# A change to a kernel

A Trainium2 kernel in raw Bass. Each change is traced through the code before it is run; then its result is given, and at the end why.

## The inputs

From the reference program:

~~~python
D_MODEL = 1024
BATCH = 1
SEQ = 2048
DEPTH = 2
DEC_BATCH = 1
DEC_SEQ = 32
PAST_LEN = 512
CHUNK = 64
EPS = 1e-6
H_A = 4
DK_A = 64
DV_A = 128
GATE_RANK_A = 16
GATE_NORM_A = 16.0
W_A = H_A * DV_A
H_B = 8
KVH_B = 2
G_B = H_B // KVH_B
HD_B = 64
W_B = H_B * HD_B
WINDOW = 128
WINDOW_CHUNKS = WINDOW // CHUNK
N_BUCKETS = 32
MAX_DISTANCE = 128
D_INNER_C = 2 * D_MODEL
P_C = 64
H_C = D_INNER_C // P_C
G_C = 4
HPG_C = H_C // G_C
N_C = 128
CONV_W = 4
CONV_DIM = D_INNER_C + 2 * G_C * N_C
N_AB = (DEPTH + 1) // 2
N_CL = DEPTH // 2
SPLIT_AB = (H_A * DK_A, H_A * DK_A, W_A, GATE_RANK_A, W_A, W_B, KVH_B * HD_B, KVH_B * HD_B, W_B)
D_IN_AB = 2 * H_A * DK_A + 2 * W_A + GATE_RANK_A + 2 * W_B + 2 * KVH_B * HD_B
SPLIT_C = (D_INNER_C, CONV_DIM, H_C)
D_IN_C = D_INNER_C + CONV_DIM + H_C
kernel_name = 'hybrid_gla_swa_ssd_stream_step'
F32 = jnp.float32
_drawn_inputs = setup_inputs
def setup_inputs(seed: int = 0) -> dict:
    key = jax.random.key(seed)
    ks = jax.random.split(key, 32)
    def nrm(i, shape, scale):
        return jax.random.normal(ks[i], shape, F32) * scale
    win_rows = min(WINDOW, PAST_LEN)
    dt0 = jnp.exp(jax.random.uniform(ks[20], (N_CL, H_C), F32) * (math.log(0.1) - math.log(0.001)) + math.log(0.001))
    dt_bias = dt0 + jnp.log(-jnp.expm1(-dt0))
    return {
        'x_prompt': nrm(0, (BATCH, SEQ, D_MODEL), 1.0),
        'x_sample': nrm(1, (DEC_BATCH, DEC_SEQ, D_MODEL), 1.0),
        'cache_swa_k': nrm(2, (N_AB, DEC_BATCH, win_rows, KVH_B, HD_B), 1.0),
        'cache_swa_v': nrm(3, (N_AB, DEC_BATCH, win_rows, KVH_B, HD_B), 1.0),
        'state_gla': nrm(4, (N_AB, DEC_BATCH, H_A, DK_A, DV_A), 0.5),
        'state_ssd': nrm(5, (N_CL, DEC_BATCH, H_C, P_C, N_C), 0.5),
        'state_conv': nrm(6, (N_CL, DEC_BATCH, CONV_W - 1, CONV_DIM), 1.0),
        'rms_g': 1.0 + nrm(7, (DEPTH, D_MODEL), 0.02),
        'w_in_ab': nrm(8, (N_AB, D_MODEL, D_IN_AB), D_MODEL ** -0.5),
        'w_gate_up_a': nrm(9, (N_AB, GATE_RANK_A, H_A * DK_A), GATE_RANK_A ** -0.5),
        'b_gate_a': nrm(10, (N_AB, H_A * DK_A), 0.1),
        'g_out_a': 1.0 + nrm(11, (N_AB, DV_A), 0.02),
        'g_q_b': 1.0 + nrm(12, (N_AB, HD_B), 0.02),
        'g_k_b': 1.0 + nrm(13, (N_AB, HD_B), 0.02),
        'sink_b': nrm(14, (N_AB, H_B), 0.5),
        'rel_bias': nrm(15, (N_BUCKETS, H_B), 0.5),
        'w_out_ab': nrm(16, (N_AB, W_A + W_B, D_MODEL), (W_A + W_B) ** -0.5),
        'w_in_c': nrm(17, (N_CL, D_MODEL, D_IN_C), D_MODEL ** -0.5),
        'conv_w_c': nrm(18, (N_CL, CONV_W, CONV_DIM), CONV_W ** -0.5),
        'conv_b_c': nrm(19, (N_CL, CONV_DIM), 0.02),
        'dt_bias_c': dt_bias,
        'a_log_c': jnp.log(jax.random.uniform(ks[21], (N_CL, H_C), F32, 1.0, 16.0)),
        'd_skip_c': 1.0 + nrm(22, (N_CL, H_C), 0.1),
        'g_y_c': 1.0 + nrm(23, (N_CL, D_INNER_C), 0.02),
        'w_out_c': nrm(24, (N_CL, D_INNER_C, D_MODEL), D_INNER_C ** -0.5),
    }
def setup_inputs(seed=0):
    import zlib
    import numpy as np
    out = dict(_drawn_inputs(seed))
    spreads = {}
    factors = {'g_out_a': 4.422, 'g_q_b': 8.0, 'g_k_b': 2.836, 'sink_b': 8.0, 'g_y_c': 4.055}
    for name, (base, spread) in spreads.items():
        noise = np.random.default_rng([zlib.crc32(name.encode()), seed]).standard_normal(out[name].shape)
        drawn = base * np.exp(spread * noise) if base else spread * noise
        out[name] = jnp.asarray(drawn.astype(out[name].dtype))
    for name, factor in factors.items():
        out[name] = (out[name] * factor).astype(out[name].dtype)
    return out
~~~

## The kernel

This version passes the check below. Parts that the changes do not touch are left out, as marked.

~~~python
from contextlib import ExitStack
import numpy as np
import concourse.bass as bass
from concourse import mybir
ALU = mybir.AluOpType
ACT = mybir.ActivationFunctionType
AX = mybir.AxisListType
F32 = mybir.dt.float32
U32 = mybir.dt.uint32
F32R = mybir.dt.float32r
P = 128
DM = 1024
KT = DM // P
SEQ, DEC = 2048, 32
NT = 1 + SEQ // P
EPS = 1e-6
HA, DK, DV, RANK = 4, 64, 128, 16
HB, KVH, HD = 8, 2, 64
NBUCK, WIN = 32, 128
GC, HPG, PC, NC, HC = 4, 8, 64, 128, 32
DI = 2048
GW = DI // GC
# ... lines 23 to 70 left out
def bc(ap, n):
    a, b = ap.shape
    return ap.unsqueeze(2).to_broadcast([a, b, n])
def two_views(nc, stack, raw, low, shape):
    with ExitStack() as first:
        r = first.enter_context(nc.sbuf_tensor(raw, shape, F32))
    return r, stack.enter_context(nc.sbuf_tensor(low, shape, F32R))
# ... lines 78 to 90 left out
def program(nc, a, o):
    ctx = ExitStack()
    with ctx:
        psum = [ctx.enter_context(nc.psum_tensor(f"bank{i}", [P, 512], F32)) for i in range(8)]
        def sb(name, shape, stack=ctx):
            return stack.enter_context(nc.sbuf_tensor(name, shape, F32))
        c = {}
        c["ident"] = sb("ident", [P, P])
# ... lines 99 to 142 left out
def setup(nc, a, c, d, w, psum):
    with ExitStack() as ctx:
        def sb(name, shape):
            return ctx.enter_context(nc.sbuf_tensor(name, shape, F32))
# ... lines 147 to 229 left out
                nc.tensor.transpose(psum[k][:, 0:n], src[:, :], c["ident"][0:n, 0:n]).then_inc(s["cols_full"], 1)
    return s
class Tile:
    def __init__(self, t, odd=0):
        self.t, self.fixed = t, isinstance(t, int)
        self.buf = (t if self.fixed else odd) % 2
        self.sample = self.fixed and t == 0
        self.R = DEC if self.sample else P
        self.nth2 = t + 2 - self.buf
# ... lines 239 to 248 left out
def since(eng, sem, x, back, n=1):
    if not x.fixed or x.t >= back:
        eng.wait_ge(sem, n * (x.t - back + 1))
def layer_gla(nc, a, o, c, d, w, psum):
    with ExitStack() as ctx:
        def sb(name, shape, dtype=F32):
            return ctx.enter_context(nc.sbuf_tensor(name, shape, dtype))
# ... lines 256 to 276 left out
        oh, ol = sb("oa_high", [P, 4, P], F32R), sb("oa_low", [P, 4, P], F32R)
        st = sb("st", [P, 64])
        S = [sb("S_sample", [P, 2, DV]), sb("S_prompt", [P, 2, DV])]
# ... lines 280 to 481 left out
        def _(dve):
# ... lines 483 to 567 left out
            def gated(x):
# ... lines 569 to 573 left out
                z3 = zt[0:R, :].rearrange("p (h v) -> p h v", h=HA)
# ... lines 575 to 613 left out
        def _(pe):
            M, T = nc.tensor.matmul, nc.tensor.transpose
# ... lines 616 to 656 left out
            def gate_low(x):
                pe.wait_ge(s["vg_copied"], x.t + 1)
                since(pe, s["b_scal"], x, 1)
                T(B_G[0:RANK, 0:x.R], vg[x.buf][0:x.R, 512 + 256:512 + A_VG], c["ident"][0:x.R, 0:x.R]).then_inc(s["glt_full"], 1)
# ... lines 661 to 728 left out
def layer_swa(nc, a, o, c, d, w, psum):
    with ExitStack() as ctx:
        def sb(name, shape, dtype=F32):
            return ctx.enter_context(nc.sbuf_tensor(name, shape, dtype))
# ... lines 733 to 739 left out
        oh, ol = sb("oT_high", [P, KT, P], F32R), sb("oT_low", [P, KT, P], F32R)
# ... lines 741 to 746 left out
        zb = [sb(f"zb{i}", [P, HB * HD]) for i in range(2)]
        qn = sb("qn", [P, HB * HD])
        qT = sb("qT", [P, HB // 2, P])
        sqk = sb("sqk", [P, P])
        kdup = sb("kdup", [P, KVH, 2, HD])
        kz = sb("kz", [P, KVH, 2, 2 * P])
        vcur = sb("vcur", [P, KVH * HD])
        vprev = sb("vprev", [P, KVH * HD])
        sc = sb("sc", [P, HB, 2 * P])
        pT = sb("pT", [P, 2, 4, P])
        st = sb("st_b", [P, 64])
        st2 = sb("st2", [P, 64])
        st3 = sb("st3", [P, 32])
        dtw = sb("dtw", [HC, 3, P])
        dtac = sb("dtac", [HC, 2, P])
# ... lines 762 to 779 stand in the diff
            wo = a["w_out_ab"][0].rearrange("(k p) n -> k p n", p=P)
            def weights(k):
                sp.wait_ge(s["w_low"], k + 1)
# ... lines 783 to 799 left out
            def store_x1(x):
                sp.wait_ge(s["x1_made"], x.t + 1)
                sp.dma_start(d["x1"][x.t][0:x.R, :], x1[0:x.R, :]).then_inc(s["x1_out"], 16)
            def store_h1(x):
                t, R = x.t, x.R
                sp.wait_ge(s["h2_half"], 2 * t + 2)
                for dst, src in ((d["h1h"], h1h), (d["h1l"], h1l)):
                    sp.dma_start(dst[t].rearrange("p (k r) -> p k r", k=KT)[:, :, 0:R], src[:, :, 0:R].bitcast(F32)).then_inc(s["hT_out"], 16)
            def store_dt(x):
# ... lines 809 to 811 left out
                sp.wait_ge(s["dtok_made"], t + 1)
                sp.dma_start(d["dtok"][t][0:R, :], dtok[0:R, :]).then_inc(s["dt_out"], 16)
            def start(x, n):
# ... lines 815 to 818 left out
                sp.dma_start(vprev[:, :], a["cache_swa_v"][0, 0].rearrange("r k e -> r (k e)")).then_inc(s["kcache_in"], 16)
# ... lines 820 to 833 left out
                sp.dma_start(o["swa_v_sample"][0, 0].rearrange("r k e -> r (k e)"), vcur[0:DEC, :]).then_inc(s["fin_out"], 16)
# ... lines 835 to 862 left out
            sp.dma_start(o["swa_v_prompt"][0, 0].rearrange("r k e -> r (k e)"), vcur[:, :]).then_inc(s["fin_out"], 16)
# ... lines 864 to 868 left out
        def _(pool):
            nc.gpsimd.memset(kz[:, :, :, :], 0.0).then_inc(s["init0"], 1)
            nc.gpsimd.memset(vcur[:, :], 0.0).then_inc(s["init0"], 1)
            pool.wait_ge(s["bias_in"], 32)
            nc.gpsimd.tensor_tensor(bias[:, :, :], bias[:, :, :],
                                    band.unsqueeze(1).to_broadcast([P, HB, 2 * P]), ALU.add).then_inc(s["bias_made"], 1)
# ... lines 875 to 878 left out
            def shift(t):
# ... lines 880 to 886 left out
                pool.wait_ge(s["pv_full"], 2 * t + 2)
                pool.sem_inc(s["pool_step"], 1)
                nc.gpsimd.tensor_copy(vprev[:, :], vcur[:, :]).then_inc(s["kv_shifted"], 1)
# ... lines 890 to 893 left out
        def _(act):
            A = nc.scalar.activation
            cq, cp, cn, cdt = (Chain(act, y) for y in (s["act_q"], s["act_p"], s["act_n"], s["act_dt"]))
            def weights_high(k):
                if k < KT:
                    act.wait_ge(c["wb_in"][k], 32)
                    A(wh[:, k, :], raw[:, k, :], ACT.Copy, scale=c["vec"][:, V_RMS0 + k:V_RMS0 + k + 1]).then_inc(s["w_high"], 1)
                else:
                    act.wait_ge(wo_in[k - KT], 16)
                    A(vh[:, k - KT, :], raw[:, k - KT, :], ACT.Copy).then_inc(s["w_high"], 1)
            def softmax(x, half):
# ... lines 905 to 908 left out
                for h in range(4 * half, 4 * half + 4):
                    ins = A(sc[0:R, h, 0:nk], sc[0:R, h, 0:nk], ACT.Exp, bias=st2[0:R, 8 + h:9 + h],
# ... lines 911 to 916 left out
            def weights_turned(x, half):
                R = x.R
                act.wait_ge(s["pt_full"], 2 * x.t + half + 1)
                if half == 0:
                    since(act, s["pv_full"], x, 1, 2)
                else:
# ... lines 923 to 932 stand in the diff
                for k in range(KT):
                    A(xh[:, k, :], xr[:, k, :], ACT.Copy, scale=c["vec"][:, V_RMS1 + k:V_RMS1 + k + 1]).then_inc(c["x_high"], 1)
            def x1_squares(x):
                R = x.R
                cn.tile(x.t)
                act.wait_ge(s["x1_made"], x.t + 1)
                since(act, s["dt_full"], x, 1)
                since(act, s["h2_half"], x, 1, 2)
                A(xn[0:R, :], x1[0:R, :], ACT.Square, accum_out=st2[0:R, 48:49]).then_inc(s["x1_sq"], 1)
                act.wait_ge(s["x1_var"], x.t + 1)
                cn(A(st2[0:R, 50:51], st2[0:R, 49:50], ACT.Ln))
                A(st2[0:R, 51:52], st2[0:R, 50:51], ACT.Exp, scale=-0.5).then_inc(s["x1_ln"], 1)
            def x1_normed(x):
                R = x.R
                act.wait_ge(s["x1_rstd"], x.t + 1)
                A(xn[0:R, :], x1[0:R, :], ACT.Copy, scale=st2[0:R, 53:54]).then_inc(s["xn2_made"], 1)
            def x1_high(x):
                since(act, s["hT_out"], x, 1, 32)
# ... lines 951 to 960 stand in the diff
                act.wait_ge(s["dt_full"], t + 1)
                A(dtw[:, 0, 0:R], B_DT[0:HC, 0:R], ACT.Abs, bias=c["dtb"][:, 0:1]).then_inc(s["dt_abs"], 1)
                act.wait_ge(s["dt_abs"], t + 1)
                cdt(A(dtw[:, 1, 0:R], dtw[:, 0, 0:R], ACT.Exp, scale=-1.0))
                A(dtw[:, 1, 0:R], dtw[:, 1, 0:R], ACT.Ln, bias=1.0).then_inc(s["dt_ln"], 1)
            def squares(x):
# ... lines 967 to 972 left out
                A(qn[0:R, :], B_QB[0:R, :], ACT.Square).then_inc(s["qb_sq"], 1)
                act.wait_ge(s["qb_var"], t + 1)
                cq(A(st[0:R, 34:44], st[0:R, 24:34], ACT.Ln))
                A(st[0:R, 44:54], st[0:R, 34:44], ACT.Exp, scale=-0.5).then_inc(s["qb_ln"], 1)
# ... lines 977 to 983 stand in the diff
                R = x.R
                since(act, s["kv_shifted"], x, 1, 2)
                if not x.sample:
                    act.wait_ge(s["fin_out"], 32)
                A(vcur[0:R, :], kvin[0:R, P:2 * P], ACT.Copy).then_inc(s["v_copied"], 1)
                act.wait_ge(s["ktr_full"], x.t + 1)
                kp = B_KT[:, 0:KVH * P].rearrange("p (j r) -> p j r", j=KVH)
                A(kz[0:HD, :, 0, P:P + R], kp[0:HD, :, 0:R], ACT.Copy)
                A(kz[HD:P, :, 1, P:P + R], kp[HD:P, :, 0:R], ACT.Copy).then_inc(s["kz_made"], 1)
            def start(x, n):
# ... lines 994 to 999 left out
                A(kz[HD:P, :, 1, 0:P], B_KT[HD:P, 0:KVH * P].rearrange("p (j r) -> p j r", j=KVH), ACT.Copy).then_inc(s["kcache_kept"], 1)
# ... lines 1001 to 1005 left out
            def step(x, n, m):
                first = x.fixed and x.t == 0
                before = None if first else Tile(x.t - 1, 1 - x.buf)
# ... lines 1009 to 1012 left out
                    x1_normed(before)
                softmax(x, 1)
# ... lines 1015 to 1026 stand in the diff
                softmax(x, 0)
# ... lines 1028 to 1038 stand in the diff
                quarters(x)
                x1_high(x)
                time_step(x)
            tiles(start, step, end, act)
        @block.vector
        def _(dve):
            V = nc.vector
            cq, ck, cm, cd, cn, cdt = (Chain(dve, y) for y in (
# ... lines 1047 to 1058 left out
            def scores(x):
# ... lines 1060 to 1069 left out
                for b in range(4):
                    dve.wait_ge(s["sc_full"], 4 * t + 2 * (b // 2) + 2)
                    h = 4 * (b // 2) + b % 2
                    V.tensor_tensor(sc[0:R, h:h + 3:2, 0:nk],
                                    B_SC[b][0:R, :].rearrange("p (f k) -> p f k", f=2)[:, :, 0:nk],
                                    bias[0:R, h:h + 3:2, 0:nk], ALU.add).then_inc(s["sc_added"], 1)
                dve.wait_ge(s["sc_added"], 4 * t + 4)
                cm(V.tensor_reduce(st3[0:R, 16:24], sc[0:R, :, 0:nk], AX.X, ALU.max))
                cm(V.tensor_tensor(st3[0:R, 16:24], st3[0:R, 16:24], c["sink"][0:R, :], ALU.max))
                V.tensor_tensor(st2[0:R, 32:40], c["sink"][0:R, :], st3[0:R, 16:24], ALU.subtract)
                V.tensor_scalar(st2[0:R, 8:16], st3[0:R, 16:24], -1.0, None, ALU.mult).then_inc(s["mx_made"], 1)
            def window_sums(x):
                R = x.R
                cd.tile(x.t)
                dve.wait_ge(s["p_made"], 2 * x.t + 2)
                cd(V.tensor_tensor(st3[0:R, 24:32], st2[0:R, 16:24], st2[0:R, 24:32], ALU.add))
# ... lines 1086 to 1092 stand in the diff
                if half == 0:
                    since(dve, s["pv_full"], x, 1, 2)
                else:
                    dve.wait_ge(s["pv_full"], 2 * x.t + 1)
# ... lines 1097 to 1110 stand in the diff
                    dve.wait_ge(c["x_high"], k + 1)
                    V.scalar_tensor_tensor(xl[:, k, :], xr[:, k, :], c["vec"][:, V_RMS1 + k:V_RMS1 + k + 1],
                                           xh[:, k, :].bitcast(F32), ALU.mult, ALU.subtract).then_inc(c["x_low"], 1)
            def residual(x):
                R = x.R
                dve.wait_ge(s["x1_in"], 16 * x.t + 16)
                for n in range(2):
                    dve.wait_ge(s["out_full"], 2 * x.t + n + 1)
                    ins = V.tensor_tensor(x1[0:R, 512 * n:512 * n + 512], x1[0:R, 512 * n:512 * n + 512],
                                          B_OUT[n][0:R, :], ALU.add)
                ins.then_inc(s["x1_made"], 1)
            def variance_x1(x):
                R = x.R
                dve.wait_ge(s["x1_sq"], x.t + 1)
                V.tensor_scalar(st2[0:R, 49:50], st2[0:R, 48:49], 1.0 / DM, EPS, ALU.mult, ALU.add).then_inc(s["x1_var"], 1)
            def norm_x1(x):
                R = x.R
                cn.tile(x.t)
                dve.wait_ge(s["x1_ln"], x.t + 1)
                newton(cn, st2[0:R, 51:52], st2[0:R, 49:50], st2[0:R, 52:53], st2[0:R, 53:54]).then_inc(s["x1_rstd"], 1)
            def turned_x1(x):
                t, R = x.t, x.R
                for k in range(2):
                    if k == 0:
                        since(dve, s["h2_half"], x, 1, 2)
                    dve.wait_ge(s["h2_full"], 2 * t + k + 1)
                    V.tensor_copy(h1T[:, 4 * k:4 * k + 4, 0:R],
                                  B_H2[k][:, :].rearrange("p (k r) -> p k r", k=4)[:, :, 0:R]).then_inc(s["h2_copied"], 1)
            def x1_low(x):
                t, R = x.t, x.R
                since(dve, s["hT_out"], x, 1, 32)
                for k in range(2):
                    dve.wait_ge(s["h2_high"], 2 * t + k + 1)
                    V.tensor_tensor(h1l[:, 4 * k:4 * k + 4, 0:R], h1T[:, 4 * k:4 * k + 4, 0:R],
                                    h1h[:, 4 * k:4 * k + 4, 0:R].bitcast(F32), ALU.subtract).then_inc(s["h2_half"], 1)
            def time_step(x):
                t, R = x.t, x.R
                cdt.tile(t)
                dve.wait_ge(s["dt_abs"], t + 1)
                cdt(V.tensor_scalar(dtw[:, 2, 0:R], B_DT[0:HC, 0:R], c["dtb"][:, 0:1], 0.0, ALU.add, ALU.max))
                dve.wait_ge(s["dt_ln"], t + 1)
                since(dve, s["dt_out"], x, 1, 32)
                cdt(V.tensor_tensor(dtac[:, 0, 0:R], dtw[:, 2, 0:R], dtw[:, 1, 0:R], ALU.add))
                cdt(V.tensor_scalar(dtw[:, 2, 0:R], dtac[:, 0, 0:R], c["acol"][:, 0:1], None, ALU.mult))
                V.tensor_tensor_scan(dtac[:, 1, 0:R], c["ones"][0:HC, 0:R], dtw[:, 2, 0:R], 0.0, ALU.mult, ALU.add).then_inc(s["dtac_made"], 1)
            def time_step_tok(x):
                R = x.R
                dve.wait_ge(s["dttr_full"], x.t + 1)
                V.tensor_copy(dtok[0:R, :].rearrange("p (g e h) -> p e g h", g=GC, e=2),
                              B_DTT[0:R, P:P + 2 * HC].rearrange("p (e g h) -> p e g h", e=2, g=GC)).then_inc(s["dtok_made"], 1)
            def variances(x):
# ... lines 1162 to 1168 left out
                V.tensor_scalar(st[0:R, 32:34], st2[0:R, 40:42], 1.0 / HD, EPS, ALU.mult, ALU.add).then_inc(s["qb_var"], 1)
            def window_in(x):
# ... lines 1171 to 1174 left out
                V.tensor_tensor(qn[0:R, :].rearrange("p (h e) -> p h e", h=HB),
                                B_QB[0:R, :].rearrange("p (h e) -> p h e", h=HB),
                                bc(st3[0:R, 0:8], HD), ALU.mult).then_inc(s["qn_made"], 1)
# ... lines 1178 to 1188 left out
            def window_gate(x):
                R = x.R
                dve.wait_ge(s["zb_tanh"], x.t + 1)
                zt = zb[x.buf][0:R, :]
                V.scalar_tensor_tensor(zt, zt, 1.0, B_ZB[0:R, :], ALU.add, ALU.mult).then_inc(s["zb_made"], 1)
            def queries_turned(x):
                dve.wait_ge(s["qtr_full"], x.t + 1)
                since(dve, s["sc_full"], x, 1, 4)
                V.tensor_scalar(qT[:, :, 0:x.R], B_QT[:, :].rearrange("p (k r) -> p k r", k=4)[:, :, 0:x.R],
                                c["vec"][:, V_GQ:V_GQ + 1], None, ALU.mult).then_inc(s["qT_made"], 1)
            def start(x, n):
                V.tensor_reduce(fold[:, :], c["ident"][:, :].rearrange("p (j h) -> p h j", h=HC), AX.X, ALU.add).then_inc(s["fold_made"], 1)
# ... lines 1201 to 1208 left out
            def step(x, n, m):
                first = x.fixed and x.t == 0
                before = None if first else Tile(x.t - 1, 1 - x.buf)
# ... lines 1212 to 1218 left out
                window_sums(x)
                weights_turned(x, 0)
                variances(n)
# ... lines 1222 to 1235 stand in the diff
                scores(x)
                variance_x1(before)
                norm_x1(before)
                window_sums(x)
# ... lines 1240 to 1251 stand in the diff
                norm_x1(x)
                turned_x1(x)
                x1_low(x)
                time_step(x)
                time_step_tok(x)
            tiles(start, step, end, dve)
        @block.tensor
        def _(pe):
            M, T = nc.tensor.matmul, nc.tensor.transpose
# ... lines 1261 to 1269 left out
            def queries(x):
                pe.wait_ge(s["h_in"], 32 * x.t + 32)
                since(pe, s["qT_made"], x, 1)
                project(B_QB[0:x.R, :], x, 0, s["qb_full"])
            def gate(x, lo=0, hi=KT):
                if lo == 0:
                    since(pe, s["zb_made"], x, 1)
                project(B_ZB[0:x.R, :], x, 512, s["zb_full"], lo, hi)
            def scores(x):
                R, nk = x.R, P + x.R
# ... lines 1280 to 1286 stand in the diff
                            out = B_SC[2 * j + e][0:R, 2 * P * (pr % 2):2 * P * (pr % 2) + nk]
                            ins = M(out, qT[lo:hi, pr, 0:R], kz[lo:hi, j, e, 0:nk], start=True, stop=True)
                    ins.then_inc(s["sc_full"], 2)
            def turn_weights(x, half):
                R = x.R
                pe.wait_ge(s["p_made"], 2 * x.t + half + 1)
                pe.wait_ge(s["sc_added"], 4 * x.t + 4)
                for kt in range(2):
                    n = P if kt == 0 else R
                    for h in range(4):
                        ins = T(B_PT[2 * half + kt][0:n, h * P:h * P + R], sc[0:R, 4 * half + h, kt * P:kt * P + n], c["ident"][0:R, 0:R])
                ins.then_inc(s["pt_full"], 1)
            def weighted(x, half):
                R = x.R
# ... lines 1301 to 1310 stand in the diff
                    if x.sample:
                        pe.wait_ge(s["w_low"], KT + k + 1)
                    for p, (y, wt) in enumerate(((oh, vh), (oh, vl), (ol, vh))):
                        ins = M(B_OUT[n][0:x.R, :], y[:, k, 0:x.R], wt[:, k, 512 * n:512 * n + 512],
                                start=(k == 0 and p == 0), stop=(k == KT - 1 and p == 2))
                return ins
            def output_start(x, n, lo, hi):
# ... lines 1318 to 1337 stand in the diff
                for k in range(KT):
                    ins = T(B_H2[k // 4][:, (k % 4) * P:(k % 4) * P + R], xn[0:R, k * P:(k + 1) * P], c["ident"][0:R, 0:R])
                    if k % 4 == 3:
                        ins.then_inc(s["h2_full"], 1)
            def steps_in(x):
                t, R = x.t, x.R
# ... lines 1344 to 1349 stand in the diff
                ins.then_inc(s["dtq_full"], 1)
            def steps_sum(x):
                pe.wait_ge(s["dtq_copied"], x.t + 1)
                if x.sample:
                    pe.wait_ge(s["fold_made"], 1)
                M(B_DT[0:HC, 0:x.R], fold[:, :], dtq[:, 0:x.R], start=True, stop=True).then_inc(s["dt_full"], 1)
            def time_step(x):
                R = x.R
                pe.wait_ge(s["init0"], 2)
                pe.wait_ge(s["dtac_made"], x.t + 1)
                for e in range(2):
                    ins = T(B_DTT[0:R, P + e * HC:P + (e + 1) * HC], dtac[:, e, 0:R], c["ident"][0:HC, 0:HC])
                ins.then_inc(s["dttr_full"], 1)
# ... lines 1363 to 1383 left out
            def step(x, n, m):
                first = x.fixed and x.t == 0
                before = None if first else Tile(x.t - 1, 1 - x.buf)
# ... lines 1387 to 1389 left out
                turn_weights(x, 0)
                if before is not None:
# ... lines 1392 to 1429 stand in the diff
                time_step(x)
            tiles(start, step, end, pe)
    return s
def layer_c(nc, a, o, c, d, region, wc, psum):
    with ExitStack() as ctx:
        def sb(name, shape, dtype=F32):
            return ctx.enter_context(nc.sbuf_tensor(name, shape, dtype))
        xh, xl, _, zr = c_weights(region)
        zl = region[1][:, 2 * KT * CG:].rearrange("p (k n) -> p k n", k=KT)
        zh = sb("wz_high", [P, KT, GW], F32R)
# ... lines 1440 to 1447 left out
        ed = sb("ed", [P, HPG, P])
        cbm = sb("cbm", [P, P])
        bt = sb("b_tok", [P, P])
        xdt = sb("xdt", [P, GW])
# ... lines 1452 to 1454 left out
        yb = sb("yb", [P, GW])
# ... lines 1456 to 1463 left out
        s = names(nc, "c", """zw_high zw_low h_in0 h_in1 ac_in s0_in
            act_norm dve_conv dve_y dve_w dve_norm pool_chain pool_step tail_set
            uj_full uj_made conv0_made conv_made x_tanh xc_made z_full z_tanh zs_made
            ed_made e_made xtr_full bt_made cb_full cbm_made m_made xdt_made xd_made xw_made eac_made
            inter_full inter_used intra_full intra_used sup_full st_new
            yb_made y_sq y_var y_ln y_rstd yn_made ytr_full yT_made y_out
# ... lines 1470 to 1476 stand in the diff
            def __init__(self, g, v, odd, first, par):
                self.g, self.v, self.first, self.par = g, v, first, par
# ... lines 1479 to 1504 left out
        def done(eng, sem, x, n=1):
            if x is not None:
                eng.wait_ge(sem, n * (x.u + 1))
# ... lines 1508 to 1621 left out
        def _(act):
# ... lines 1623 to 1629 left out
            def channels(h):
                v = h.v
                act.wait_ge(s["tail_set"], v + 1)
                if h.first:
                    for n, i in enumerate(h.slots):
                        act.wait_ge(s["uj_full"], 3 * v + n + 1)
                        A(ub[:, i, 3:3 + DEC], B_U[n % 2][:, 0:DEC], ACT.Copy)
                        A(ub[:, i, UP:UW], B_U[n % 2][:, DEC:DEC + 2 * P], ACT.Copy).then_inc(s["uj_made"], 1)
                else:
                    act.wait_ge(s["uj_full"], 3 * v + 2)
                    A(ub[:, h.lo:h.lo + 2, UP:UW], B_U[0][:, :].rearrange("p (j r) -> p j r", j=2), ACT.Copy).then_inc(s["uj_made"], 2)
                    act.wait_ge(s["uj_full"], 3 * v + 3)
                    A(ub[:, h.lo + 2, UP:UW], B_U[1][:, 0:2 * P], ACT.Copy).then_inc(s["uj_made"], 1)
# ... lines 1643 to 1656 left out
            def norm_sum(x):
                done(act, s["yb_made"], x)
                A(yn[0:x.R, :], yb[0:x.R, :], ACT.Square, accum_out=st[0:x.R, 0:1]).then_inc(s["y_sq"], 1)
            def norm(x):
# ... lines 1661 to 1666 left out
                A(yn[0:R, :], yb[0:R, :], ACT.Copy, scale=st[0:R, 5:6]).then_inc(s["yn_made"], 1)
                act.preload_act_table_set("exp_and_others")
            def weights_high(g):
                act.wait_ge(c["wx_in"], 48 * (g + 1))
                act.wait_ge(s["uj_full"], 48 * g)
                for k in range(KT):
                    A(xh[:, k, :], xr[:, k, :], ACT.Copy, scale=rms(k)).then_inc(c["x_high"], 1)
            def gate_weights_high(g):
                for k in range(KT):
                    if k % 4 == 0:
                        act.wait_ge(c[f"wz_in{k // 4}"], 16 * (g + 1))
                    A(zh[:, k, :], zr[:, k, :], ACT.Copy, scale=rms(k)).then_inc(s["zw_high"], 1)
# ... lines 1679 to 1686 left out
            def step(cur, nxt, prv):
# ... lines 1688 to 1698 left out
                A(ed[0:R, :, 0:R], ed[0:R, :, 0:R], ACT.Exp).then_inc(s["e_made"], 1)
# ... lines 1700 to 1719 left out
        def _(dve):
# ... lines 1721 to 1739 left out
            def taps(h, which):
# ... lines 1741 to 1743 left out
                for tap in which:
                    for i in h.slots:
                        ct = slot_ct(h.g, i)
                        y = acc[h.par][:, i, h.c0:AW]
                        ins = V.scalar_tensor_tensor(y, ub[:, i, h.c0 + tap:AW + tap], c["convw"][:, tap * CT + ct:tap * CT + ct + 1],
                                                     y, ALU.mult, ALU.add)
# ... lines 1750 to 1753 left out
            def activated(h):
                dve.wait_ge(s["x_tanh"], h.v + 1)
                y = acc[h.par][:, h.lo:h.lo + 3, h.c0:AW]
                V.scalar_tensor_tensor(y, th[:, :, h.c0:AW], 1.0, y, ALU.add, ALU.mult).then_inc(s["xc_made"], 1)
# ... lines 1758 to 1770 stand in the diff
            def norm(x):
                R = x.R
                cn.tile(x.u)
# ... lines 1774 to 1776 left out
                V.scalar_tensor_tensor(st[0:R, 5:6], st[0:R, 4:5], 1.5, st[0:R, 3:4], ALU.add, ALU.mult).then_inc(s["y_rstd"], 1)
            def variance(x):
                done(dve, s["y_sq"], x)
                V.tensor_scalar(st[0:x.R, 1:2], st[0:x.R, 0:1], 1.0 / GW, 4.0 * EPS, ALU.mult, ALU.add).then_inc(s["y_var"], 1)
            def turned(x, before):
# ... lines 1782 to 1784 left out
                V.tensor_tensor(yT[:, :, 0:R], B_YT[:, :].rearrange("p (k r) -> p k r", k=4)[:, :, 0:R],
                                bc(c["vec"][:, V_GY + 4 * g:V_GY + 4 * g + 4], R), ALU.mult).then_inc(s["yT_made"], 1)
            def gate(x):
                done(dve, s["z_tanh"], x)
                z = zs[x.buf][0:x.R, :]
                V.scalar_tensor_tensor(z, z, 1.0, B_Z[0:x.R, :], ALU.add, ALU.mult).then_inc(s["zs_made"], 1)
            def scan(x, before, nxt):
# ... lines 1792 to 1794 left out
                V.tensor_tensor(heads(xdt[0:R, :]), heads(B_XT[0:R, :]), bc(dtk[0:R, 0:HPG], PC), ALU.mult).then_inc(s["xdt_made"], 1)
                done(dve, s["cb_full"], x)
                V.tensor_copy(bt[0:R, :], B_CB[0:R, 0:P]).then_inc(s["bt_made"], 1)
                V.tensor_tensor(cbm[0:R, 0:R], B_CB[0:R, P:P + R], c["causal"][0:R, 0:R], ALU.mult).then_inc(s["cbm_made"], 1)
                done(dve, s["e_made"], x)
                done(dve, s["xdt_made"], x)
                V.tensor_tensor(heads(xw[0:R, :]), heads(xdt[0:R, :]), bc(ed[0:R, :, R - 1], PC), ALU.mult).then_inc(s["xw_made"], 1)
# ... lines 1802 to 1807 left out
                V.tensor_tensor(heads(xd[0:R, :]), heads(B_XT[0:R, :]), bc(c["dskip"][0:R, g * HPG:(g + 1) * HPG], PC), ALU.mult).then_inc(s["xd_made"], 1)
# ... lines 1809 to 1811 left out
                V.tensor_tensor(heads(yb[0:R, :]), heads(B_INTER[0:R, :]), bc(eac[0:R, :], PC), ALU.mult).then_inc(s["inter_used"], 1)
# ... lines 1813 to 1820 left out
                V.tensor_tensor(ST[:, :], ST[:, :], B_SUP[:, :], ALU.add).then_inc(s["st_new"], 1)
# ... lines 1822 to 1825 left out
            def gate_weights_low(g):
                for k in range(KT):
                    dve.wait_ge(s["zw_high"], KT * g + k + 1)
                    V.scalar_tensor_tensor(zl[:, k, :], zr[:, k, :], rms(k), zh[:, k, :].bitcast(F32), ALU.mult, ALU.subtract).then_inc(s["zw_low"], 1)
# ... lines 1830 to 1872 left out
        def _(pe):
            M, T = nc.tensor.matmul, nc.tensor.transpose
# ... lines 1875 to 1939 left out
            def step(cur, nxt, prv):
# ... lines 1941 to 1948 left out
                if prv is not None and not alone(cur):
                    turned(prv)
                pe.wait_ge(s["xc_made"], cur.halves)
# ... lines 1952 to 1958 stand in the diff
                M(B_INTER[0:R, :], y[:, 1, off:off + R], ST[:, :], start=True, stop=True).then_inc(s["inter_full"], 1)
                if h is not None:
                    channels(h, cur, 1)
# ... lines 1962 to 1972 stand in the diff
                if cur.sample:
                    export(cur, prv, 0)
                if cur.last:
                    export(cur, prv, 1)
# ... lines 1977 to 1983 left out
def project_c(nc, a, o, c, d, region, wc, psum):
    with ExitStack() as ctx:
        def sb(name, shape, dtype=F32):
            return ctx.enter_context(nc.sbuf_tensor(name, shape, dtype))
# ... lines 1988 to 2033 left out
        def _(act):
            def y_high(x):
                act.wait_ge(y_in[x.buf], 8 * x.nth2)
                since(act, s["sum_full"], x, 2, 2)
                nc.scalar.activation(yh[x.buf][:, :, 0:x.R], yT[x.buf][:, :, 0:x.R], ACT.Copy).then_inc(s["y_high"], 1)
            def start(x, n):
                for n in range(2):
                    act.wait_ge((c["wc_in"], s["wc1_in"])[n], 16)
                    for k in range(K):
                        if n == 0 and k == 5:
                            y_high(x)
                        nc.scalar.activation(high[n][:, k, :], raw[n][:, k, :], ACT.Copy).then_inc(s["w_high"], 1)
# ... lines 2046 to 2051 left out
        def _(dve):
            V = nc.vector
            for i in range(2):
                dve.wait_ge(s["tail_full"], i + 1)
                V.tensor_copy(tl[i][:, :], psum[6 + i][0:3 * CT, 0:P]).then_inc(s["tail_copied"], 1)
# ... lines 2057 to 2060 left out
            def sums(x):
                dve.wait_ge(x_in[x.buf], 8 * x.nth2)
                for n in range(2):
                    y = x1[x.buf][0:x.R, N * n:N * n + N]
                    dve.wait_ge(s["sum_full"], 2 * x.t + n + 1)
                    V.tensor_tensor(y, y, B_SUM[x.buf][n][0:x.R, :], ALU.add).then_inc(s["sum_made"], 1)
# ... lines 2067 to 2078 left out
        def _(pe):
# ... lines 2080 to 2094 left out
            def start(x, n):
                for i in range(2):
                    nc.tensor.transpose(psum[6 + i][0:3 * CT, 0:P], c["tails"][:, i, :, :].rearrange("p j c -> p (j c)"), c["ident"][:, :]).then_inc(s["tail_full"], 1)
# ... lines 2098 to 2111 left out
    half, exact = NBUCK // 2, NBUCK // 4
# ... lines 2113 to 2131 left out
    ins = {n: nc.dram_tensor(f"in_{n}", v.shape, F32, kind="ExternalInput").ap() for n, v in arrays.items()}
# ... lines 2133 to 2136 left out
~~~

## The check

Each version is built for the chip and then run in the instruction-level simulator with its race detector on. The run must end, and the outputs must be finite and agree with the reference within bounds. A version can fail by a data race, a semaphore race, a deadlock, NaN or inf, wrong values, a read of memory that it has not written, or a refusal by the build. The simulator fills memory that was never written with NaN and refuses most reads of bytes that still belong to an earlier tile.

## Change 1, to the kernel above

~~~diff
--- before.py
+++ after.py
@@ -762,18 +762,21 @@
         dtok = sb("dtok_t", [P, 2 * HC])
         dtq = sb("dt_quarters", [P, P])
         fold = sb("dt_fold", [P, HC])
+        gT = sb("gate_T", [P, 4, P])
         s = names(nc, "swa", """wo_in0 wo_in1 wo_in2 wo_in3 wo_in4 wo_in5 wo_in6 wo_in7 bias_in bias_made bprev_out bprev_in wdt_made w_high w_low kcache_in h_in kv_in oa_in x1_in fin_out x1_out hT_out dt_out
             act_q act_p act_n act_dt dve_q dve_k dve_m dve_d dve_n dve_dt
             init0 kcache_full kcache_kept pool_step kv_shifted bias_set
             qb_full qb_sq q_summed kv_sq v_copied qb_var qb_ln qn_made kn_made qtr_full qT_made ktr_full kz_made
             zb_full zb_tanh zb_made sc_full sc_added mx_made p_made pt_full pt0_copied pt1_copied pv_full pv_taken
-            otr_b ob_high ob_low out_full x1_made x1_sq x1_var x1_ln x1_rstd xn2_made h2_full h2_copied h2_high h2_half
+            zw_made gt_full gt_copied ob_high ob_low out_full x1_made x1_sq x1_var x1_ln x1_rstd xn2_made h2_full h2_copied h2_high h2_half
             dtq_full dtq_copied fold_made dt_full dt_abs dt_ln dtac_made dttr_full dtok_made""")
         block = ctx.enter_context(nc.Block())
         xp = a["x_prompt"][0].rearrange("(t r) m -> t r m", r=P)
         B_SC = psum[0:4]
-        B_PT, B_PV, B_OTB, B_KT, B_QB, B_ZB, B_OUT = psum[0:4], psum[0:2], psum[2], psum[3], psum[4], psum[6], (psum[5], psum[7])
-        B_QT, B_H2, B_DT, B_DTT, B_DTQ = B_QB, (psum[5], psum[7]), psum[7], psum[7], psum[7]
+        B_PT, B_PV, B_GT, B_KT, B_QB, B_ZB, B_OUT = psum[0:4], psum[0], psum[1], psum[3], psum[4], psum[6], (psum[5], psum[7])
+        B_QT, B_H2, B_DT, B_DTT, B_DTQ = B_QB, (psum[5], psum[7]), psum[2], psum[2], psum[2]
+        og_of = lambda x: zb[x.buf][:, :].rearrange("p (k r) -> p k r", k=4)
+        by_head = lambda bank, R: bank[:, :].rearrange("p (k r) -> p k r", k=4)[:, :, 0:R]
         wo_in = [s[f"wo_in{k}"] for k in range(KT)]
         @block.sync
         def _(sp):
@@ -923,10 +926,18 @@
                     act.wait_ge(s["pv_full"], 2 * x.t + 1)
                 A(pT[:, 0, :, 0:R], B_PT[2 * half][:, :].rearrange("p (h r) -> p h r", h=4)[:, :, 0:R],
                   ACT.Copy).then_inc(s["pt0_copied"], 1)
+            def gate_turned(x):
+                act.wait_ge(s["gt_full"], x.t + 1)
+                since(act, s["pv_taken"], x, 1, 2)
+                A(gT[:, :, 0:x.R], by_head(B_GT, x.R), ACT.Copy).then_inc(s["gt_copied"], 1)
             def ob_high(x):
-                act.wait_ge(s["otr_b"], x.t + 1)
+                act.wait_ge(s["pv_taken"], 2 * x.t + 2)
                 since(act, s["out_full"], x, 1, 2)
-                A(oh[:, 4:8, 0:x.R], B_OTB[:, :].rearrange("p (k r) -> p k r", k=4)[:, :, 0:x.R], ACT.Copy).then_inc(s["ob_high"], 1)
+                A(oh[:, 4:8, 0:x.R], og_of(x)[:, :, 0:x.R], ACT.Copy).then_inc(s["ob_high"], 1)
+            def quarters(x):
+                act.wait_ge(s["dtq_full"], x.t + 1)
+                since(act, s["dt_full"], x, 1)
+                A(dtq[:, 0:x.R], B_DTQ[:, 2 * P:2 * P + x.R], ACT.Copy).then_inc(s["dtq_copied"], 1)
             def channel_weights_high():
                 act.wait_ge(c["wx_in"], 48)
                 act.wait_ge(s["zb_full"], NT)
@@ -951,10 +962,6 @@
                 for k in range(2):
                     act.wait_ge(s["h2_copied"], 2 * x.t + k + 1)
                     A(h1h[:, 4 * k:4 * k + 4, 0:x.R], h1T[:, 4 * k:4 * k + 4, 0:x.R], ACT.Copy).then_inc(s["h2_high"], 1)
-            def quarters(x):
-                act.wait_ge(s["dtq_full"], x.t + 1)
-                since(act, s["dt_full"], x, 1)
-                A(dtq[:, 0:x.R], B_DTQ[:, 2 * P:2 * P + x.R], ACT.Copy).then_inc(s["dtq_copied"], 1)
             def time_step(x):
                 t, R = x.t, x.R
                 cdt.tile(t)
@@ -977,7 +984,7 @@
             def window_gate(x):
                 act.preload_act_table_set("exp_and_others")
                 act.wait_ge(s["zb_full"], x.t + 1)
-                since(act, s["otr_b"], x, 2)
+                since(act, s["ob_low"], x, 2)
                 A(zb[x.buf][0:x.R, :], B_ZB[0:x.R, :], ACT.Tanh, scale=0.5).then_inc(s["zb_tanh"], 1)
                 act.preload_act_table_set("natural_log_exp_and_others")
             def keys_turned(x):
@@ -1015,12 +1022,15 @@
                 weights_turned(x, 0)
                 squares(n)
                 if before is not None:
+                    x1_high(before)
+                weights_turned(x, 1)
+                gate_turned(x)
+                window_gate(n)
+                if before is not None:
                     quarters(before)
-                    x1_high(before)
+                ob_high(x)
+                if before is not None:
                     time_step(before)
-                window_gate(n)
-                weights_turned(x, 1)
-                ob_high(x)
                 keys_turned(n)
             def end(x):
                 x1_squares(Tile(x.t - 1))
@@ -1028,11 +1038,12 @@
                 x1_normed(Tile(x.t - 1))
                 softmax(x, 1)
                 weights_turned(x, 0)
+                x1_high(Tile(x.t - 1))
+                weights_turned(x, 1)
+                gate_turned(x)
                 quarters(Tile(x.t - 1))
-                x1_high(Tile(x.t - 1))
+                ob_high(x)
                 time_step(Tile(x.t - 1))
-                weights_turned(x, 1)
-                ob_high(x)
                 channel_weights_high()
                 x1_squares(x)
                 x1_normed(x)
@@ -1086,7 +1097,7 @@
                 cd(V.tensor_scalar(st3[0:R, 24:32], st3[0:R, 24:32], 2.0, None, ALU.mult))
                 cd(V.reciprocal(st3[0:R, 24:32], st3[0:R, 24:32]))
                 z3 = zb[x.buf][0:R, :].rearrange("p (h v) -> p h v", h=HB)
-                cd(V.tensor_tensor(z3, z3, bc(st3[0:R, 24:32], HD), ALU.mult))
+                V.tensor_tensor(z3, z3, bc(st3[0:R, 24:32], HD), ALU.mult).then_inc(s["zw_made"], 1)
             def weights_turned(x, half):
                 R = x.R
                 dve.wait_ge(s["pt_full"], 2 * x.t + half + 1)
@@ -1097,14 +1108,13 @@
                 V.tensor_copy(pT[0:R, 1, :, 0:R],
                               B_PT[2 * half + 1][0:R, :].rearrange("p (h r) -> p h r", h=4)[:, :, 0:R]).then_inc(s["pt1_copied"], 1)
             def weighted(x, half):
-                R = x.R
+                R, k = x.R, 2 * half
                 dve.wait_ge(s["pv_full"], 2 * x.t + half + 1)
-                zh = zb[x.buf][0:R, 256 * half:256 * half + 256].rearrange("p (h v) -> p h v", h=4)
-                V.tensor_tensor(zh, B_PV[half][0:R, :].rearrange("p (h v) -> p h v", h=4)[:, :, HD * half:HD * half + HD],
-                                zh, ALU.mult).then_inc(s["pv_taken"], 1)
+                dve.wait_ge(s["gt_copied"], x.t + 1)
+                V.tensor_tensor(og_of(x)[:, k:k + 2, 0:R], by_head(B_PV, R)[:, k:k + 2, :], gT[:, k:k + 2, 0:R], ALU.mult).then_inc(s["pv_taken"], 1)
             def ob_low(x):
                 dve.wait_ge(s["ob_high"], x.t + 1)
-                V.tensor_tensor(ol[:, 4:8, 0:x.R], B_OTB[:, :].rearrange("p (k r) -> p k r", k=4)[:, :, 0:x.R],
+                V.tensor_tensor(ol[:, 4:8, 0:x.R], og_of(x)[:, :, 0:x.R],
                                 oh[:, 4:8, 0:x.R].bitcast(F32), ALU.subtract).then_inc(s["ob_low"], 1)
             def channel_weights_low():
                 for k in range(KT):
@@ -1222,14 +1232,15 @@
                 window_in(n)
                 if before is not None:
                     x1_low(before)
+                weights_turned(x, 1)
+                weighted(x, 0)
+                weighted(x, 1)
+                window_gate(n)
+                ob_low(x)
+                queries_turned(n)
+                if before is not None:
                     time_step(before)
                     time_step_tok(before)
-                weights_turned(x, 1)
-                weighted(x, 0)
-                window_gate(n)
-                weighted(x, 1)
-                queries_turned(n)
-                ob_low(x)
             def end(x):
                 before = Tile(x.t - 1)
                 residual(before)
@@ -1240,12 +1251,12 @@
                 weights_turned(x, 0)
                 turned_x1(before)
                 x1_low(before)
-                time_step(before)
                 weights_turned(x, 1)
                 weighted(x, 0)
-                time_step_tok(before)
                 weighted(x, 1)
                 ob_low(x)
+                time_step(before)
+                time_step_tok(before)
                 channel_weights_low()
                 residual(x)
                 variance_x1(x)
@@ -1280,7 +1291,7 @@
                 pe.wait_ge(s["kz_made"], x.t + 1)
                 pe.wait_ge(s["qT_made"], x.t + 1)
                 since(pe, s["pv_taken"], x, 1, 2)
-                since(pe, s["ob_low"], x, 1)
+                since(pe, s["dtok_made"], x, 2)
                 for j in range(2):
                     for pr in (2 * j, 2 * j + 1):
                         for e, (lo, hi) in enumerate(((0, HD), (HD, P))):
@@ -1301,10 +1312,12 @@
                 pe.wait_ge(s["pt0_copied"], 2 * x.t + half + 1)
                 pe.wait_ge(s["pt1_copied"], 2 * x.t + half + 1)
                 pe.wait_ge(s["v_copied"], x.t + 1)
-                for h in range(4):
-                    out = B_PV[half][0:R, h * P:(h + 1) * P]
-                    M(out, pT[:, 0, h, 0:R], vprev[:, :], start=True, stop=False)
-                    ins = M(out, pT[0:R, 1, h, 0:R], vcur[0:R, :], start=False, stop=True)
+                own, k = slice(half * HD, (half + 1) * HD), 2 * half
+                out = by_head(B_PV, R)
+                for e in range(2):
+                    M(out[e * HD:(e + 1) * HD, k:k + 2, :], vprev[:, own], pT[:, 0, e:4:2, 0:R], start=True, stop=False)
+                for e in range(2):
+                    ins = M(out[e * HD:(e + 1) * HD, k:k + 2, :], vcur[0:R, own], pT[0:R, 1, e:4:2, 0:R], start=False, stop=True)
                 ins.then_inc(s["pv_full"], 1)
             def partial(x, n, lo, hi):
                 for k in range(lo, hi):
@@ -1318,20 +1331,19 @@
                 if n == 0:
                     pe.wait_ge(s["oa_in"], 32 * x.t + 32)
                     since(pe, s["h2_copied"], x, 1, 2)
-                else:
-                    since(pe, s["dtok_made"], x, 1)
                 partial(x, n, lo, hi)
-            def turn_ob(x):
-                R = x.R
+            def turn_gate(x):
+                R = x.R
+                pe.wait_ge(s["zw_made"], x.t + 1)
+                pe.wait_ge(s["pt1_copied"], 2 * x.t + 1)
+                since(pe, s["gt_copied"], x, 1)
                 for k in range(4):
-                    if k % 2 == 0:
-                        pe.wait_ge(s["pv_taken"], 2 * x.t + 1 + k // 2)
-                    ins = T(B_OTB[:, k * P:k * P + R], zb[x.buf][0:R, k * P:(k + 1) * P], c["ident"][0:R, 0:R])
-                ins.then_inc(s["otr_b"], 1)
-            def output_end(x):
-                pe.wait_ge(s["ob_low"], x.t + 1)
-                for n in range(2):
-                    partial(x, n, 4, KT).then_inc(s["out_full"], 1)
+                    ins = T(B_GT[:, k * P:k * P + R], zb[x.buf][0:R, k * P:(k + 1) * P], c["ident"][0:R, 0:R])
+                ins.then_inc(s["gt_full"], 1)
+            def output_end(x, n):
+                if n == 0:
+                    pe.wait_ge(s["ob_low"], x.t + 1)
+                partial(x, n, 4, KT).then_inc(s["out_full"], 1)
             def turn_x1(x):
                 R = x.R
                 pe.wait_ge(s["xn2_made"], x.t + 1)
@@ -1344,6 +1356,8 @@
                 pe.wait_ge(s["h2_copied"], 2 * t + 2)
                 if x.sample:
                     pe.wait_ge(s["wdt_made"], 1)
+                if t + 1 < NT if x.fixed else True:
+                    pe.wait_ge(s["pt0_copied"], 2 * t + 4)
                 for k in range(KT):
                     j = HC * (k % 4)
                     ins = M(B_DTQ[j:j + HC, 2 * P:2 * P + R], wdt[:, k, :], h1T[:, k, 0:R], start=(k < 4), stop=(k >= 4))
@@ -1392,38 +1406,38 @@
                     turn_x1(before)
                 gate(n, 2, KT)
                 turn_weights(x, 1)
+                turn_gate(x)
+                output_start(x, 0, 0, 4)
                 if before is not None:
                     steps_in(before)
-                output_start(x, 0, 0, 1)
+                weighted(x, 0)
+                weighted(x, 1)
+                output_start(x, 1, 0, 2)
                 if before is not None:
                     steps_sum(before)
-                partial(x, 0, 1, 4)
-                if before is not None:
-                    time_step(before)
-                weighted(x, 0)
-                output_start(x, 1, 0, 1)
-                weighted(x, 1)
-                partial(x, 1, 1, 2)
-                turn_ob(x)
                 turn_q(n)
                 turn_k(n)
                 partial(x, 1, 2, 4)
-                output_end(x)
+                output_end(x, 0)
+                if before is not None:
+                    time_step(before)
+                output_end(x, 1)
             def end(x):
                 before = Tile(x.t - 1)
                 scores(x)
                 turn_weights(x, 0)
                 turn_x1(before)
+                turn_weights(x, 1)
+                turn_gate(x)
+                output_start(x, 0, 0, 4)
                 steps_in(before)
-                turn_weights(x, 1)
-                steps_sum(before)
                 weighted(x, 0)
-                time_step(before)
-                output_start(x, 0, 0, 4)
                 weighted(x, 1)
                 output_start(x, 1, 0, 4)
-                turn_ob(x)
-                output_end(x)
+                steps_sum(before)
+                output_end(x, 0)
+                time_step(before)
+                output_end(x, 1)
                 turn_x1(x)
                 steps_in(x)
                 steps_sum(x)
@@ -1470,7 +1484,7 @@
             s0_full exp_full srow_made state_out""")
         block = ctx.enter_context(nc.Block())
         (B_U, B_Z, B_YT, B_XT, B_CB, B_INTER, B_INTRA, B_SUP, B_STATE) = (
-            psum[0:2], psum[2], psum[3], psum[4], psum[5], psum[6], (psum[7], psum[5]), psum[4], psum[3])
+            psum[0:2], psum[2], psum[3], psum[4], psum[5], psum[6], psum[7], psum[4], psum[3])
         SLOT_W = (GW, GW + NC, 0, P, 2 * P, 3 * P)
         slot_ct = lambda g, i: (16 + g, 20 + g, 4 * g, 4 * g + 1, 4 * g + 2, 4 * g + 3)[i]
         class Half:
@@ -1758,13 +1772,8 @@
             def heads_sum(x):
                 R = x.R
                 cy.tile(x.u)
-                for half in range(2):
-                    dve.wait_ge(s["intra_full"], 2 * x.u + half + 1)
-                    yv = yb[0:R, 256 * half:256 * half + 256].rearrange("p (q e c) -> p q e c", q=2, e=2)
-                    iv = B_INTRA[half][0:R, :].rearrange("p (q f e c) -> p q f e c", q=2, f=2, e=2)
-                    for e in range(2):
-                        ins = V.tensor_tensor(yv[:, :, e, :], yv[:, :, e, :], iv[:, :, e, e, :], ALU.add)
-                ins.then_inc(s["intra_used"], 1)
+                done(dve, s["intra_full"], x)
+                V.tensor_tensor(yb[0:R, :], yb[0:R, :], B_INTRA[0:R, :], ALU.add).then_inc(s["intra_used"], 1)
                 done(dve, s["intra_used"], x)
                 done(dve, s["zs_made"], x)
                 V.tensor_tensor(yb[0:R, :], yb[0:R, :], zs[x.buf][0:R, :], ALU.mult).then_inc(s["yb_made"], 1)
@@ -1952,7 +1961,7 @@
                 for j in range(4):
                     ins = T(B_XT[0:R, j * P:(j + 1) * P], y[:, 2 + j, off:off + R], c["ident"][:, :])
                 ins.then_inc(s["xtr_full"], 1)
-                done(pe, s["intra_used"], prv)
+                done(pe, s["cbm_made"], prv)
                 T(B_CB[0:R, 0:P], y[:, 0, off:off + R], c["ident"][:, :])
                 M(B_CB[0:R, P:P + R], y[:, 0, off:off + R], y[:, 1, off:off + R], start=True, stop=True).then_inc(s["cb_full"], 1)
                 done(pe, s["inter_used"], prv)
@@ -1962,11 +1971,10 @@
                 done(pe, s["m_made"], cur)
                 if alone(cur):
                     turned(prv)
+                done(pe, s["intra_used"], prv)
                 for n in range(HPG):
-                    ins = M(B_INTRA[n // 4][0:R, (n % 4) * P:(n % 4 + 1) * P], ed[0:R, n, 0:R],
-                            xdt[0:R, (n // 2) * P:(n // 2 + 1) * P], start=True, stop=True)
-                    if n % 4 == 3:
-                        ins.then_inc(s["intra_full"], 1)
+                    ins = M(B_INTRA[0:R, n * PC:(n + 1) * PC], ed[0:R, n, 0:R], xdt[0:R, n * PC:(n + 1) * PC], start=True, stop=True)
+                ins.then_inc(s["intra_full"], 1)
                 done(pe, s["xw_made"], cur)
                 done(pe, s["xd_made"], cur)
                 M(B_SUP[:, :], bt[0:R, :], xw[0:R, :], start=True, stop=True).then_inc(s["sup_full"], 1)
~~~

### Trace

1. Hunks in order.
 - Swa head: adds `gT` [128,4,128], which is 2 KiB per partition. `zw_made gt_full gt_copied` replace `otr_b`. `B_PV` becomes bank 0 alone, `B_GT` bank 1, and `B_DT/B_DTT/B_DTQ` move from bank 7 to bank 2.
 - Scalar queue: adds `gate_turned`, `ob_high` reads `zb`, `quarters` moves up, `window_gate` waits on `ob_low`, and the order in `step`/`end` changes.
 - Vector queue: `zw_made` is added, `weighted` multiplies `B_PV` by `gT` into `zb`, `ob_low` reads `zb`, and `time_step` moves later.
 - Tensor queue: the `scores` guard becomes `dtok_made`, the attention product is produced transposed, `turn_gate` replaces `turn_ob`, `output_end` is split, `steps_in` gains a wait on `pt0_copied`, and the order changes.
 - Layer c: `B_INTRA` becomes bank 7 alone, with 64-column outputs per head and changed guards.

2. Does the transposed product keep its head layout? In `weighted`, local head h = 2f+e of half `half` takes key/value head `half`, through `own`. The output row is 64e+d and the block is 2*half+f, so the feature is 128(2*half+f)+64e+d = 64(4*half+2f+e)+d. That matches block k of the transposed `zb` in `gT`. `e:4:2` picks heads e and e+2, giving f = 0 and 1. The layout holds.

3. Do the `start` flags spoil a partial sum? For e=0 the output covers partitions 0–63, for e=1 partitions 64–127, so the two starts touch different quadrants. The Trainium skill's PSUM page says that `first_mm` clears bits over the bank and the written quadrants only. Half 1's starts clear bits of half 0's columns after that group has ended, and the data stays. This closes. PSUM is the output and the operands are SBUF, so they are legal; the vector `weighted` has one PSUM input only.

4. Who writes `zb` and `gT` before they are read? `z3` increments `zw_made`; `turn_gate` waits for t+1 and transposes; `gate_turned` waits `gt_full` and raises `gt_copied`; `weighted` waits `gt_copied` before it overwrites `zb`. `ob_high` waits `pv_taken` 2t+2 and `ob_low` waits `ob_high`. Reuse two tiles later is held by `since(act, s["ob_low"], x, 2)`. This chain is closed.

5. Can bank 0 be read by one engine while another writes it? The tensor queue's `weighted(x, 1)` waits for `pt0_copied`, `pt1_copied` at 2t+2 and `v_copied`, but not for `pv_taken`. The vector queue runs `weights_turned(x, 1)`, then `weighted(x, 0)`, which reads columns 0–255 of bank 0 on all partitions. The tensor engine writes columns 256–511 of the same bank and quadrants. `gt_copied` follows the half-1 copy on the scalar queue, so the read starts somewhat after the write may start; nothing makes the write finish first. The old code kept the halves in banks 0 and 1. The PSUM page says disjoint columns still collide. This is a possible bank conflict, dependent on overlap in time.

6. What satisfies the new wait in `steps_in`? The line is `pe.wait_ge(s["pt0_copied"], 2 * t + 4)` with t the tile before. For x.t=1 the tile before is a fixed t=0; `t + 1 < NT` is 1 < 17, so the wait is for 4. The scalar `weights_turned` raises `pt0_copied` once per half: tile 0 gives 1 and 2, tile 1 half 0 gives 3, and tile 1 half 1 gives 4.

7. What does the fourth increment need? With half=1 the scalar code takes the branch `act.wait_ge(s["pv_full"], 2 * x.t + 1)`, which for x.t=1 is 3. It protects the single `pT` buffer, unchanged as [128,2,4,128]. `pv_full` rises only in the tensor queue's `weighted`: tile 0 gives 1 and 2, and `weighted(1,0)` gives 3.

8. Where does `weighted(1,0)` stand in the new tensor order? The printed `step` is `turn_weights(x, 1)`, `turn_gate(x)`, `output_start(x, 0, 0, 4)`, `steps_in(before)`, `weighted(x, 0)`. So `steps_in(0)` waits for `pt0_copied` 4, the scalar queue waits for `pv_full` 3 before producing it, and `pv_full` 3 comes from an instruction behind `steps_in(0)` on the waiting queue. Could a later instruction pass the wait? The tensor queue's waits are in program order; only weight loads are pulled ahead, and no matmul is. The cycle is closed.

9. Does the old order explain why no cycle existed? The wait is new; old `steps_in` wrote bank 7 and needed no `pt0_copied`. In `end`, `steps_in(before)` also precedes `weighted(x, 0)`: t=15 waits for 34, which needs `pv_full` 33 from `weighted(16,0)`. The same cycle stands there. For a middle tile x.t=8 the wait is for 18, needing `pv_full` 17 from a later instruction. It repeats on every trip, the first being x.t=1.

10. Is tile 0 itself able to run? `before` is None, so `steps_in` is skipped; half 0 goes `pt_full` 1, copies, `weighted(0,0)`, then half 1. `turn_gate(0)` needs `zw_made` 1, raised by `window_sums` after `p_made` 2, and `pt1_copied` 1, raised by half 0's copy. No cycle there.

11. Layer c, briefly. `B_INTRA` uses bank 7, 8 heads × 64 columns = 512, exactly one bank; each start finishes its own group. `done(pe, s["intra_used"], prv)` guards reuse, and `cbm_made` guards bank 5. `intra_full` rises once per unit and `heads_sum` waits u+1. The adds read [R,512] in head order, which matches `xdt`. This closes.

12. Weighing: the cycle in steps 6 to 8 holds on every schedule from tile 1. The bank overlap of step 5 can come earlier, at tile 0, but depends on timing for a small 32-row tile. The forecast is a hang in the second tile of the window layer, with the bank conflict as the alternative.

Verdict before the run: it deadlocks (chance of passing: 3 in 100).

### Result

The version failed with a data race.

~~~text
PsumBankConflict: PSUM bank conflict (core 0): DVE READ(bank0) and the earlier PE WRITE(bank0) both use PSUM bank 0, partitions 0-31, and nothing orders them: the earlier instruction is PE instruction #2387 and engine DVE is only synchronized with PE instructions through #2386.
Prior Instruction I-4408 :  PE Matmult wait:S[swa_v_copied]>=1 out=[dt.float32@bank0_set+256:[[512, 64], [128, 2], [1, 32]]] in=[dt.float32@pT_set:[[1024, 128], [256, 2], [1, 32]], dt.float32@vprev_set+64:[[128, 128], [1, 64]]] start_tensor_calc=True stop_tensor_calc=False tile_size=(128, 64) tile_position=(0, 0) 
Current Instruction I-3482 : DVE TensorTensor wait:S[swa_gt_copied]>=1 out=[dt.float32@zb0_set:[[512, 128], [128, 2], [1, 32]]] in=[dt.float32@bank0_set:[[512, 128], [128, 2], [1, 32]], dt.float32@gate_T_set:[[512, 128], [128, 2], [1, 32]]] op=AluOpType.mult  update:S[swa_pv_taken]++1
~~~

## Trying a fix

Step 5 found this race: I-4408 writes bank 0 for half 1 while I-3482, waiting on `swa_gt_copied`, reads half 0. Vector must wait for both halves. Steps 6 to 9 hold too: `steps_in(before)` must follow `weighted(x, 0)` in `step` and `end`.

~~~diff
--- before.py
+++ after.py
@@ -1110,5 +1110,5 @@
             def weighted(x, half):
                 R, k = x.R, 2 * half
-                dve.wait_ge(s["pv_full"], 2 * x.t + half + 1)
+                dve.wait_ge(s["pv_full"], 2 * x.t + 2)
                 dve.wait_ge(s["gt_copied"], x.t + 1)
                 V.tensor_tensor(og_of(x)[:, k:k + 2, 0:R], by_head(B_PV, R)[:, k:k + 2, :], gT[:, k:k + 2, 0:R], ALU.mult).then_inc(s["pv_taken"], 1)
@@ -1409,7 +1409,7 @@
                 turn_gate(x)
                 output_start(x, 0, 0, 4)
+                weighted(x, 0)
                 if before is not None:
                     steps_in(before)
-                weighted(x, 0)
                 weighted(x, 1)
                 output_start(x, 1, 0, 2)
@@ -1431,6 +1431,6 @@
                 turn_gate(x)
                 output_start(x, 0, 0, 4)
+                weighted(x, 0)
                 steps_in(before)
-                weighted(x, 0)
                 weighted(x, 1)
                 output_start(x, 1, 0, 4)
~~~

Both reads of bank 0 now follow both writes, and `scores` still waits for `pv_taken`. The half-1 copies precede the vector wait, so no cycle arises. `weighted(x, 0)` raises the `pv_full` count that frees `pT`, after which `pt0_copied` reaches `2 * t + 4` and `steps_in` may use bank 2. No count or space changes. The remaining risk is a left-out wait, likely on `intra_full` in layer c or in the sync queue. Chance of passing: 85 in 100.

The patched version passed the check.

The run confirms all three hunks together; none was tested alone, and the patched version was not run on a chip. The patch cures the race: the first `weighted` call's awaited count rises from 2t+1 to 2t+2, so the forecast's "No count" holds only for increments. It gives up the overlap of half 0's multiply with half 1's matmuls, and `steps_in(before)` starts after half 0's product. The left-out waits were marked as a guess. The try's "Vector must wait for both halves" is too strong: by the printed code, a wait of the tensor queue on `pv_taken` 2t+1 before half 1's matmuls would also order the pair; that was not run.

## Why change 1 failed

The rule comes from the checker and from the Trainium skill's PSUM page: a TensorE write and a VectorE read of one bank and quadrant need an order between them, and disjoint columns supply none. Before the change the halves stood in separate banks, so this pair needed none. By that page a run on a chip would go wrong where the two overlap in time: error 1004 and mostly wrong data for the reader. Not run on a chip.

The trace in hindsight. Step 5 reached the exact pair, but closed it as "a possible bank conflict, dependent on overlap in time", and step 12 ranked a hang at tile 1 above it. It was assumed that overlap must occur before the checker objects; the message says "nothing orders them". The printed waits settle it at tile 0: the read waits for `pv_full` 1 and `gt_copied` 1, neither of which needs a matmul of `weighted(0, 1)`, and the matmuls of half 1 have no wait on `pv_taken`. Step 10 found tile 0 free of a cycle, so this access comes before tile 1.

Step 5's "columns 0–255" holds for a 128-row tile but is too wide for tile 0: with R=32 the read covers columns 0–31 and 128–159. Its "columns 256–511" is too wide in the same way: the write covers columns 256–287 and 384–415.

The cycle of steps 6 to 9 recounts correctly: 4, 3, then 34 and 33. No run showed it, since the race ended the first run and the patched version lacks it: `weighted(x, 0)` now stands ahead of `steps_in(before)` in `step` and in `end`.

To carry over. When a change moves two products from separate PSUM banks into the same quadrants of one bank, check that every read of the first waits for the last matmul of the second, or that the second waits for that read; disjoint columns do not separate them. An unordered pair in an early tile outranks a deadlock in a later one.
